# A change to a kernel

A Trainium2 kernel in Tile. Each change is traced through the code before it is run; then its result is given, and at the end why.

## The inputs

From the reference program:

~~~python
D_MODEL = 1024
BATCH = 1
SEQ = 512
DEPTH = 1
D_CONV = D_MODEL // 2
CONV_WIDTH = 31
GROUP_DIM = 64
N_HEADS = 8
N_KV_HEADS = 2
HEAD_DIM = 64
D_ATTN = N_HEADS * HEAD_DIM
D_KV = N_KV_HEADS * HEAD_DIM
WINDOW = 128
BLOCK = 128
D_IN = 2 * D_CONV + D_ATTN + 2 * D_KV
N_GROUPS = 4
EXPERTS_PER_GROUP = 8
N_EXPERTS = N_GROUPS * EXPERTS_PER_GROUP
TOP_K = 2
D_EXPERT = D_MODEL // 4
ALPHA = (2.0 * DEPTH) ** 0.25
BETA = (8.0 * DEPTH) ** -0.25
EPS = 1e-5
NEG_INF = -1e30
kernel_name = "hymba_conformer_swa_sink_hmoe_deepnorm_adaln"
_drawn_inputs = setup_inputs
def setup_inputs(seed: int = 0) -> dict:
    key = jax.random.key(seed)
    ks = jax.random.split(key, 32)
    L, D = DEPTH, D_MODEL
    nrm = lambda k, shp, s: jax.random.normal(k, shp, jnp.float32) * s
    col_scale = jnp.concatenate([
        jnp.full((2 * D_CONV,), BETA), jnp.ones((D_ATTN + D_KV,)), jnp.full((D_KV,), BETA)])
    return {
        "x": nrm(ks[0], (BATCH, SEQ, D), 1.0),
        "c": nrm(ks[1], (BATCH, D), 1.0),
        "w_ada": nrm(ks[2], (L, D, 6 * D), 0.5 * D ** -0.5),
        "b_ada": nrm(ks[3], (L, 6 * D), 0.02),
        "w_in": nrm(ks[4], (L, D, D_IN), D ** -0.5) * col_scale,
        "b_in": nrm(ks[5], (L, D_IN), 0.02),
        "conv_w": nrm(ks[6], (L, CONV_WIDTH, D_CONV), CONV_WIDTH ** -0.5),
        "conv_b": nrm(ks[7], (L, D_CONV), 0.02),
        "conv_ln_g": 1.0 + nrm(ks[8], (L, D_CONV), 0.02),
        "conv_ln_b": nrm(ks[9], (L, D_CONV), 0.02),
        "conv_out_g": 1.0 + nrm(ks[10], (L, D_CONV), 0.02),
        "sinks": nrm(ks[11], (L, N_HEADS), 0.5),
        "attn_out_g": 1.0 + nrm(ks[12], (L, D_ATTN), 0.02),
        "w_out": nrm(ks[13], (L, D_CONV + D_ATTN, D), (D_CONV + D_ATTN) ** -0.5 * BETA),
        "b_out": nrm(ks[14], (L, D), 0.02),
        "ln1_g": 1.0 + nrm(ks[15], (L, D), 0.02),
        "ln1_b": nrm(ks[16], (L, D), 0.02),
        "w_router_group": nrm(ks[17], (L, D, N_GROUPS), D ** -0.5),
        "b_router_group": nrm(ks[18], (L, N_GROUPS), 0.01),
        "w_router_expert": nrm(ks[19], (L, D, N_EXPERTS), D ** -0.5),
        "b_router_expert": nrm(ks[20], (L, N_EXPERTS), 0.01),
        "w_gate": nrm(ks[21], (L, N_EXPERTS, D, D_EXPERT), D ** -0.5 * BETA),
        "w_up": nrm(ks[22], (L, N_EXPERTS, D, D_EXPERT), D ** -0.5 * BETA),
        "w_down": nrm(ks[23], (L, N_EXPERTS, D_EXPERT, D), D_EXPERT ** -0.5 * BETA),
        "ln2_g": 1.0 + nrm(ks[24], (L, D), 0.02),
        "ln2_b": nrm(ks[25], (L, D), 0.02),
    }
def setup_inputs(seed=0):
    import zlib
    import numpy as np
    out = dict(_drawn_inputs(seed))
    spreads = {}
    factors = {'b_ada': 4.806,
     'b_in': 5.545,
     'conv_b': 7.882,
     'conv_ln_g': 8.0,
     'conv_ln_b': 8.0,
     'conv_out_g': 8.0,
     'sinks': 8.0,
     'attn_out_g': 8.0,
     'b_out': 8.0,
     'ln1_g': 2.848,
     'ln1_b': 2.85,
     'w_router_group': 4.556,
     'b_router_group': 8.0,
     'w_router_expert': 4.519,
     'b_router_expert': 8.0,
     'w_gate': 4.15,
     'w_up': 3.991,
     'w_down': 4.012,
     'ln2_g': 2.859,
     'ln2_b': 2.806}
    for name, (base, spread) in spreads.items():
        noise = np.random.default_rng([zlib.crc32(name.encode()), seed]).standard_normal(out[name].shape)
        drawn = base * np.exp(spread * noise) if base else spread * noise
        out[name] = __import__('jax').numpy.asarray(drawn.astype(out[name].dtype))
    for name, factor in factors.items():
        out[name] = (out[name] * factor).astype(out[name].dtype)
    return out
~~~

## The kernel

This version passes the check below. Parts that the changes do not touch are left out, as marked.

~~~python
from contextlib import ExitStack
import concourse.bass as bass
import concourse.tile as tile
from concourse import mybir
from concourse.masks import make_identity
from concourse._compat import with_exitstack
# ... lines 7 to 12 stand in the diff
ALU = mybir.AluOpType
ET = mybir.EngineType
AX = mybir.AxisListType
P = 128
SEQ = 512
D = 1024
NB = 4
KD = 8
NE = 32
FE = 256
DC = 512
TAPS = 31
ALPHA = 2.0 ** 0.25
EPS = 1e-5
BIGN = -1e30
NOSLOT = 4096.0
@with_exitstack
def hymba_block(ctx, tc, x, c, w_ada, b_ada, w_in, b_in, conv_w, conv_b, conv_ln_g, conv_ln_b,
                conv_out_g, sinks, attn_out_g, w_out, b_out, ln1_g, ln1_b, w_rg, b_rg, w_re, b_re,
                w_gate, w_up, w_down, ln2_g, ln2_b, out, dbg=None):
    nc = tc.nc
    x, out = x[0], out[0]
    w_ada, b_ada, w_in, w_out = w_ada[0], b_ada[0], w_in[0], w_out[0]
    w_gate, w_up, w_down = w_gate[0], w_up[0], w_down[0]
    dbg = dbg or {}
    def pool(name, bufs=1, **kw):
        return ctx.enter_context(tc.tile_pool(name=name, bufs=bufs, **kw))
    cst = pool("cst")
    ringW = pool("ringW", NRW)
    ringS = pool("ringS", NRS)
    dram = pool("dram", space=bass.MemoryType.DRAM)
    ps1 = ExitStack()
    ps = ps1.enter_context(tc.tile_pool(name="ps", bufs=1, space=bass.MemoryType.PSUM))
    mid = ExitStack()
    pm_ = mid.enter_context(tc.tile_pool(name="mid", bufs=1))
    p1 = ExitStack()
    ph = p1.enter_context(tc.tile_pool(name="ph", bufs=1, side="right"))
    pc1 = p1.enter_context(tc.tile_pool(name="cst1", bufs=1, side="right"))
    inp = ExitStack()
    pi = inp.enter_context(tc.tile_pool(name="inp", bufs=1, side="right"))
    def psA(name):
        return ps.tile([P, 512], F32, tag="A", name=name, bufs=4)
    def psB(name):
        return ps.tile([P, 512], F32, tag="B", name=name, bufs=2)
    def pstp(name):
        return ps.tile([P, 512], F32, tag="tp", name=name, bufs=2)
    def w4(name, dt=F32):
        return pr.tile([P, D], dt, tag="w4", name=name, bufs=4)
    def k2(name, dt=F32):
        return ph.tile([P, 512], dt, tag="k2", name=name, bufs=3)
    def bcast(ap, n):
        return bass.AP(tensor=ap.tensor, offset=ap.offset, ap=[[0, n]] + [list(a) for a in ap.ap])
    V, S, G = nc.vector, nc.scalar, nc.gpsimd
    class InOrder:
        def matmul(self, *a, **kw):
            return tc.keep_in_program_order(nc.tensor.matmul(*a, **kw))
        def transpose(self, *a, **kw):
            return tc.keep_in_program_order(nc.tensor.transpose(*a, **kw))
    T = InOrder()
    class Ring:
        def __init__(self, pl, n):
            self.pl, self.n, self.todo, self.out, self.end = pl, n, [], 0, 0
        def push(self, key, load):
            self.todo.append((key, load))
            self.pump()
        def pump(self):
            while self.todo and self.out < self.end + self.n:
                key, load = self.todo.pop(0)
                ck[key] = self.pl.tile([P, 2048], F32, tag="ck", name="ck_" + "_".join(map(str, key)))
                load(ck[key])
                self.out += 1
        def done(self, n=1):
            self.end += n
            self.pump()
    ck = {}
    RW, RS = Ring(ringW, NRW), Ring(ringS, NRS)
    stc = k2("stc")[0:24, 0:P]
    stg = k2("stg")[0:64, 0:P]
    V.memset(stg, 0.0)
    xacc = cst.tile([P, NB, D], F32, name="xacc")
# ... lines 93 to 120 left out
    bm = pc1.tile([P, 2, 512], F32, tag="bm", name="bm")
    G.memset(bm, 0.0)
    for s in (1, 2):
        later_load(bm[0:P:32, s - 1, :], b_ada[s * 2048:(s + 1) * 2048].rearrange("(j n) -> j n", j=4))
    sinkb = pc1.tile([P, 8], F32, name="sinkb")
    later_load(sinkb, bcast(sinks[0], P))
    brb = pc1.tile([P, 40], F32, name="brb")
    V.memset(brb[:, 4:8], -3e38)
    later_load(brb[:, 0:4], bcast(b_rg[0], P))
    later_load(brb[:, 8:40], bcast(b_re[0], P))
    wr = pc1.tile([P, KD, 40], F32, name="wr")
    V.memset(wr[:, :, 4:8], 0.0)
    later_load(wr[:, :, 0:4], w_rg[0].rearrange("(p k) g -> p k g", k=KD))
    later_load(wr[:, :, 8:40], w_re[0].rearrange("(p k) g -> p k g", k=KD))
    l1g = cst.tile([P, KD], F32, name="l1g")
    later_load(l1g, ln1_g[0].rearrange("(p k) -> p k", k=KD))
    l1b = cst.tile([P, KD], F32, name="l1b")
    later_load(l1b, ln1_b[0].rearrange("(p k) -> p k", k=KD))
    def load_ada0(i, h):
        def go(t):
            src = w_ada[4 * h * P:4 * (h + 1) * P, 0:2048].rearrange("(kk p) (v q n) -> p kk v q n", kk=4, v=2, q=4)
            tv = t.rearrange("p (kk v n) -> p kk v n", kk=4, v=2)
            for kk in range(4):
                nc.sync.dma_start(tv[:, kk], src[:, kk, :, i, :])
                if i and kk % 2:
                    some(1)
        return go
    def load_in(c0, c1=None):
        def go(t):
            tv = t.rearrange("p (k c) -> p k c", k=KD)
            if c1 is None:
                nc.sync.dma_start(tv, w_in[:, c0:c0 + 256].rearrange("(k p) c -> p k c", p=P))
            else:
                for s, c_ in enumerate((c0, c1)):
                    nc.sync.dma_start(tv[:, :, s * P:(s + 1) * P], w_in[:, c_:c_ + P].rearrange("(k p) c -> p k c", p=P))
        return go
    def load_ada(s, k):
        return lambda t: nc.sync.dma_start(t, w_ada[k * P:(k + 1) * P, s * 2048:(s + 1) * 2048])
    def load_quarter(i):
        cs = slice(i * 256, (i + 1) * 256)
        def load_x():
            nc.sync.dma_start(xacc[:, :, cs], x[:, cs].rearrange("(b p) n -> p b n", p=P))
        if i:
            load_x()
        for h in range(2):
            RS.push(("a0", i, h), load_ada0(i, h))
        if i == 0:
            load_x()
        for g in range(2):
            tv = ck["u", g].rearrange("p (k c) -> p k c", k=KD)[:, 2 * i:2 * i + 2, :]
            nc.sync.dma_start(tv, w_in[cs, g * DC:g * DC + 256].rearrange("(k p) c -> p k c", p=P))
    for g in range(2):
        RW.push(("u", g), lambda t: None)
    load_quarter(0)
    load_quarter(1)
    ident = cst.tile([P, P], F32, name="ident")
    make_identity(nc, ident)
    identb = pc1.tile([P, P], BF, name="identb")
    G.tensor_copy(identb, ident)
    sel = pc1.tile([P, 1], F32, name="sel")
    V.tensor_reduce(sel, ident[:, 0:P:32], axis=AX.X, op=ALU.add)
    bd = pc1.tile([P, P], F32, name="bd")
    V.memset(bd, 0.0)
    V.memset(bd[0:64, 0:64], 1.0 / 64)
    V.memset(bd[64:128, 64:128], 1.0 / 64)
    gsc = pc1.tile([P, 1], F32, name="gsc")
    V.memset(gsc, 1.0)
    V.memset(gsc[0:64, :], 1.0 / ALPHA)
    on512 = pc1.tile([P, P], F32, name="on512")
    V.memset(on512, 1.0 / DC)
    onesb = pc1.tile([P, P], BF, name="onesb")
    V.memset(onesb, 1.0)
    triu = pc1.tile([P, P], BF, name="triu")
    G.affine_select(out=triu, in_=onesb, pattern=[[1, P]], compare_op=ALU.is_gt, fill=0.0,
                    base=0, channel_multiplier=-1)
    maskf = k2("maskf")[:, 0:256]
    V.memset(maskf, 0.0)
    G.affine_select(out=maskf[:, 0:128], in_=maskf[:, 0:128], pattern=[[1, P]],
                    compare_op=ALU.is_gt, fill=BIGN, base=0, channel_multiplier=-1)
    G.affine_select(out=maskf[:, 128:256], in_=maskf[:, 128:256], pattern=[[-1, P]],
# ... lines 201 to 207 stand in the diff
    epst = cst.tile([P, 1], F32, name="epst")
    V.memset(epst, EPS)
    mhalf = cst.tile([P, 1], F32, name="mhalf")
    V.memset(mhalf, -0.5)
    s4 = pc1.tile([P, NB, 2, 4], F32, name="s4")
    V.memset(s4, 1.0)
    for k in range(2):
        G.iota(s4[:, :, k, 0], pattern=[[P, NB]], base=1, channel_multiplier=1, allow_small_or_imprecise_dtypes=True)
    tp = pstp("tp_stc")
    T.transpose(tp[:, 0:24], stc, ident[0:24, 0:24])
    colc = pc1.tile([P, 24], F32, name="colc")
    V.tensor_copy(colc, tp[:, 0:24])
    sil = pc1.tile([P, KD], F32, name="sil")
    S.activation(sil, colc[:, 0:KD], AF.Sigmoid)
    V.tensor_mul(sil, sil, colc[:, 0:KD])
    crep = pc1.tile([P, KD, 32], F32, tag="crep", name="crep")
    V.tensor_copy(crep, sil[:, :, None].to_broadcast([P, KD, 32]))
    bsc1 = pc1.tile([P, KD], F32, name="bsc1")
    V.tensor_scalar(bsc1, colc[:, 16:24], 1.0, None, op0=ALU.add)
    col = pc1.tile([P, 64], F32, name="col")
    cw = pc1.tile([P, NB, 32], F32, name="cw")
    def C(key, i=0, n=1):
        r = rows[key] + i
        return col[:, r:r + n]
    def columns():
        tp = pstp("tp_stg")
        T.transpose(tp[:, 0:64], stg, ident[0:64, 0:64])
        V.tensor_copy(col, tp[:, 0:64])
        tp = pstp("tp_cw")
        for g in range(4):
            T.transpose(tp[:, g * 32:g * 32 + TAPS], cws[:, g * P:(g + 1) * P], ident[:TAPS, :TAPS])
        V.tensor_copy(cw[:, :, 0:TAPS], tp[:, :P].rearrange("p (g t) -> p g t", t=32)[:, :, 0:TAPS])
    xT = ph.tile([P, KD, SEQ], F32, tag="b16", name="xT", bufs=1)
    def x_t(k):
        tp = pstp("tp_x")
        for b in range(NB):
            T.transpose(tp[:, b * P:(b + 1) * P], xacc[:, b, k * P:(k + 1) * P], ident)
        (V.tensor_copy if k % 2 else S.copy)(xT[:, k, :], tp)
    def ada0(acc, i, h):
        t = ck["a0", i, h].rearrange("p (kk n) -> p kk n", kk=4)
        for j in range(4):
            T.matmul(acc[j * 32:(j + 1) * 32, :], crep[:, 4 * h + j, :], t[:, j, :], start=h == 0, stop=h == 1,
                     tile_position=(0, j * 32))
        RS.done()
    sh1 = pc1.tile([P, KD], F32, name="sh1")
    sc1 = pc1.tile([P, KD], F32, name="sc1")
    def finish0(acc, i):
        ms = pi.tile([P, 512], F32, tag="ms0", name="ms0")
        V.tensor_copy(ms, acc)
        pc = pstp("pc0")[:, 0:4]
        for q in range(4):
            T.matmul(pc[:, q:q + 1], ms[:, q * P:(q + 1) * P], sel, start=True, stop=True)
        ks = slice(2 * i, 2 * i + 2)
        V.tensor_add(sc1[:, ks], pc[:, 2:4], bsc1[:, ks])
        V.tensor_add(sh1[:, ks], pc[:, 0:2], colc[:, 8 + 2 * i:10 + 2 * i])
    hh = pi.tile([P, KD, SEQ], F32R, name="hh")
    hl = pi.tile([P, KD, SEQ], F32R, name="hl")
    def h_hi(k):
        if k % 2:
            V.tensor_scalar(hh[:, k, :], xT[:, k, :], sc1[:, k:k + 1], sh1[:, k:k + 1], op0=ALU.mult, op1=ALU.add)
        else:
            S.activation(hh[:, k, :], xT[:, k, :], AF.Identity, bias=sh1[:, k:k + 1], scale=sc1[:, k:k + 1])
    def h_lo(k):
        V.tensor_scalar(xT[:, k, :], xT[:, k, :], sc1[:, k:k + 1], sh1[:, k:k + 1], op0=ALU.mult, op1=ALU.add)
        V.tensor_sub(hl[:, k, :], xT[:, k, :], hh[:, k, :].bitcast(F32))
    vp = pm_.tile([P, 4, 30 + SEQ], F32, name="vp")
    V.memset(vp[:, :, 0:30], 0.0)
    kT = pm_.tile([P, SEQ], F32, name="kT")
    vt = pm_.tile([P, NB, P], F32, name="vt")
    units = []
    def src_u(g, half):
        if g < 2:
            return lambda: [ck["u", half].rearrange("p (k c) -> p k c", k=KD)[:, :, g * P:(g + 1) * P]]
        return lambda: [ck["u", g].rearrange("p (k c) -> p k c", k=KD)[:, :, half * P:(half + 1) * P]]
    def src_q(j):
        return lambda: [ck["q", s].rearrange("p (k c) -> p k c", k=KD)[:, :, j * 64:(j + 1) * 64] for s in range(2)]
    def src_kv(half):
        return lambda: [ck["kv",].rearrange("p (k c) -> p k c", k=KD)[:, :, half * P:(half + 1) * P]]
    def split(u, a):
        srcs = units[u][1]()
        hi, lo = [pi.tile([P, 512], F32R, tag="w2", name=n, bufs=8).rearrange("p (k c) -> p k c", k=4)
# ... lines 289 to 298 left out
    def split4(u, i):
        src = units[u][1]()[0][:, 2 * i:2 * i + 2, :]
        t = pi.tile([P, 512], F32R, tag="w2", name="w4", bufs=8).rearrange("p (s k c) -> p s k c", s=2, k=2)
# ... lines 302 to 315 left out
    def conv_groups(gs):
# ... lines 317 to 323 left out
        def p(g, j):
            if j == 1:
                yps[g] = pm_.tile([P, SEQ], F32, tag="yp", name="yp", bufs=2)
                S.activation(yps[g], vp[:, g, j:j + SEQ], AF.Copy, scale=cw[:, g, j:j + 1])
                return
            t = pm_.tile([P, SEQ], F32, tag="yt", name="yt", bufs=2)
# ... lines 330 to 334 left out
        vtaps.extend(lambda g=g, j=j: v(g, j) for j in vs for g in gs)
        ptaps.extend(lambda g=g, j=j: p(g, j) for j in range(1, NPT + 1) for g in gs)
        ptaps.extend(lambda g=g: m(g) for g in gs)
# ... lines 338 to 341 left out
    held = {}
    def post_ua(g, acc):
        held[g] = acc
    def post_ub(g, acc):
        sg = pm_.tile([P, 512], F32, tag="sg", name="sg", bufs=2)
# ... lines 347 to 358 left out
    def post_v(acc):
        vT = pm_.tile([P, 512], F32, tag="sg", name="vT", bufs=2)
# ... lines 361 to 376 left out
    flat = modd.rearrange("s j n -> s (j n)")
# ... lines 378 to 456 left out
    y = ph.tile([P, KD, SEQ], F32, tag="b16", name="y", bufs=1)
# ... lines 458 to 480 left out
    pr0 = rws.enter_context(tc.tile_pool(name="rows0", bufs=1, side="right", reuse_waits="tile"))
    row = {}
    att = ExitStack()
    pa_ = att.enter_context(tc.tile_pool(name="att", bufs=1, reuse_waits="tile"))
# ... lines 485 to 499 left out
    def rstd(pm, nm, rt=None, bias=epst):
        if rt is None:
            rt = pa_.tile([P, 512], F32, tag="t2", name=nm, bufs=4)
# ... lines 503 to 523 left out
    def maxima(b, h):
        k0 = keys(b)[0]
        if h == 0:
            st_[b, "ex"] = pa_.tile([P, 4, 2, 256], F32, tag="ex", name="ex", bufs=2)
            st_[b, "s"] = [pa_.tile([P, 8], F32, tag=n, name=n, bufs=3) for n in ("nm", "es", "rs")]
# ... lines 529 to 548 left out
    def weights_t(b):
        k0 = keys(b)[0]
        ex = st_[b, "ex"]
        for kt in range(k0, 2):
            for s in range(2):
# ... lines 554 to 556 left out
                pT = pa_.tile([P, 512], F32, tag="pT", name="pT", bufs=4)
                (V.tensor_copy if s or b == 2 else S.copy)(pT, tp)
                st_[b, kt, s] = pT
    def values(b):
# ... lines 561 to 566 left out
        sq = pa_.tile([P, 512], F32, tag="t2", name="sqa", bufs=4)
# ... lines 568 to 586 left out
    def conv_sum(src, eng):
        t = pa_.tile([P, 512], F32, tag="t2", name="cs", bufs=4)
# ... lines 589 to 639 left out
    for t in range(6):
# ... lines 641 to 645 left out
        if t == 0:
            row["g1"] = pr0.tile([P, D], F32, tag="rw", name="rg1")
            nc.sync.dma_start(row["g1"], bcast(flat[0, 0:1024], P))
    sh2 = cst.tile([P, KD], F32, name="sh2")
    sc2 = cst.tile([P, KD], F32, name="sc2")
    nc.sync.dma_start(sh2, flat[0, 1024:2048].rearrange("(p k) -> p k", k=KD))
    nc.sync.dma_start(sc2, flat[1, 0:1024].rearrange("(p k) -> p k", k=KD))
    Gc = cst.tile([P, KD], F32, name="Gc")
    Bc = cst.tile([P, KD], F32, name="Bc")
# ... lines 655 to 683 left out
    row["bo"] = pc1.tile([P, D], F32, tag="bm", name="rbo")
    nc.sync.dma_start(row["bo"], bcast(b_out[0], P))
    for o in (2, 3, 0, 1):
        t = ck["wo", o].rearrange("p (k n) -> p k n", k=2)
        G.tensor_tensor(t, t, row["g1"][:, None, :].to_broadcast([P, 2, D]), op=ALU.mult)
# ... lines 689 to 691 left out
    row["lg"] = pr0.tile([P, D], F32, tag="rw", name="rlg")
    nc.sync.dma_start(row["lg"], bcast(ln1_g[0], P))
    S.activation(row["lg"], row["lg"], AF.Copy, scale=ALPHA)
    wo = [ck["wo", i // 2][:, (i % 2) * D:(i % 2 + 1) * D].rearrange("p (c k) -> p c k", k=KD) for i in range(KD)]
    pr = rws.enter_context(tc.tile_pool(name="rows", bufs=1, side="right", reuse_waits="tile"))
    seq = [ringW] * NRW + [ringS] * (NRS - 4)
    NR0 = len(seq) + NRB + 4
    NR = NR0 + NRC
# ... lines 700 to 702 left out
        t = seq[nck[0] % NR].tile([P, 2048], dt, tag="ck", name=name)
# ... lines 704 to 710 left out
    def load_dn(e, n=1):
        t = echunk(f"dn{e}").rearrange("p (k n) -> p k n", k=2)
        for i in range(n):
            fs = slice(i * D // n, (i + 1) * D // n)
            nc.sync.dma_start(t[:, :, fs], w_down[e].rearrange("(k p) n -> p k n", p=P)[:, :, fs])
        W[e, 2] = t
    def load_rows(srcs):
        t = echunk("rw").rearrange("p (a n) -> p a n", a=2)
        for i, src in enumerate(srcs):
            nc.sync.dma_start(t[:, i, :], bcast(src, P))
# ... lines 721 to 736 left out
    xhd = dram.tile([SEQ, D], F32, name="xhd")
    Aall = pc1.tile([P, NB, 32], BF, name="Aall")
    def small(nm, n, dt=F32):
        return pr.tile([P, n], dt, tag=f"s_{nm}{n}", name=nm, bufs=2 if nm in ("mv", "ve", "nmr", "st", "dd") else 1)
# ... lines 741 to 852 left out
    def gates(bs):
# ... lines 854 to 856 left out
        gs = small("gs", n)
        V.tensor_reduce(gs, dd[:, :, 0:4], axis=AX.X, op=ALU.add)
        es = small("es", n)
        V.tensor_reduce(es, dd[:, :, 4:6], axis=AX.X, op=ALU.add)
        V.tensor_mul(es, es, gs)
# ... lines 862 to 866 left out
    def tables(b):
        L = pr.tile([P, 2, 4, 32], F32R, tag="L", name="L", bufs=2)
        Rs = [k2("R", F32R) for k in range(2)]
        for k in range(2):
            V.tensor_tensor(L[:, k], Eall[:, 2 * b + k, None, :].to_broadcast([P, 4, 32]),
                            s4[:, b, k, :, None].to_broadcast([P, 4, 32]), op=ALU.mult)
            V.tensor_scalar(Rs[k], iota1, rkall[:, 2 * b + k:2 * b + k + 1], None, op0=ALU.is_equal)
# ... lines 874 to 897 left out
    rtt = pc1.tile([P, D], F32, tag="bm", name="rtt")
# ... lines 899 to 937 left out
            mid.close()
            ringB = pool("ringB", NRB, reuse_waits="tile")
            seq += [ringB] * NRB + [ringS] * 4
            emit_loads(NR0 - 4)
            ptab = psB("ptab")
            psl = psA("psl")[:, 0:32]
        moments(b)
    xg0 = [psA("xg0"), psA("xg1")]
    gather0(0, range(4))
    transposed(3, 1)
    gather0(0, range(4, KD))
    logits(3, range(4, KD))
    normal(3)
    choose([3])
    gather0(1)
    gather0(2, range(4))
    rank([3])
    gather0(2, range(4, KD))
    exps(3)
    S.preload_act_table_set("silu_and_others")
    first_slots([3])
    first_rows([3])
    gates([2])
    gather0(3)
    xt0 = cst.tile([P, KD, P], F32, name="xt0")
    for k in range(KD):
        src = xg0[k // 4][:, (k % 4) * P:(k % 4 + 1) * P]
        if k < 4:
            V.tensor_scalar(xt0[:, k, :], src, Gc[:, k:k + 1], Bc[:, k:k + 1], op0=ALU.mult, op1=ALU.add)
        else:
            S.activation(xt0[:, k, :], src, AF.Identity, bias=Bc[:, k:k + 1], scale=Gc[:, k:k + 1])
    emit_loads(NR0)
    for b in range(NB):
        residual1(b)
    for b in range(NB):
        T.matmul(pcn, onesb, Aall[:, b, :], start=b == 0, stop=b == NB - 1, skip_group_check=True)
    cnt = cst.tile([P, 32], I32, name="cnt")
    V.tensor_copy(cnt, pcn)
    done[2] = tables(2)
    gates([3])
    done[3] = tables(3)
    gu0 = psA("gu0")
    def gate_up0(ks):
        for k in ks:
            for j in range(4):
                T.matmul(gu0[j * 32:(j + 1) * 32, :], xt0[:, k, j * 32:(j + 1) * 32], W[8 * j, k // 4][:, :, k % 4, :],
                         start=k == 0, stop=k == KD - 1, tile_position=(0, j * 32))
    ENG = [ET.PE, ET.Activation, ET.DVE, ET.Pool]
    ns = {}
    def count(e, engines):
        return nc.values_load(cnt[0:1, e:e + 1], min_val=0, max_val=SEQ, engines=engines,
                              skip_runtime_bounds_check_because="counts of 512 tokens")
    def counts(q):
        if q < 8:
            ns[q] = [count(8 * j + q, ENG) for j in range(4)]
    gate_up0(range(3))
    tabs(2)
    gate_up0(range(3, 4))
    counts(0)
    tabs(3)
    gate_up0(range(4, 6))
    NS = 8 + 4 * 32
    tk = cst.tile([P, NS], F32, name="tk")
    gt = cst.tile([P, NS], F32, name="gt")
    tk2 = cst.tile([P, 64], F32, name="tk2")
    gt2 = cst.tile([P, 64], F32, name="gt2")
    idx = cst.tile([P, NS], I32, name="idx")
    def index(c0, c1):
        ixa = sxs[:, 528:528 + NS]
        V.tensor_scalar(ixa[:, c0:c1], tk[:, c0:c1], 0.0, NOSLOT, op0=ALU.is_equal, op1=ALU.mult)
        V.scalar_tensor_tensor(idx[:, c0:c1], tk[:, c0:c1], -1.0, ixa[:, c0:c1], op0=ALU.add, op1=ALU.add)
    rws.close()
    p1.close()
    mg = pool("mg", side="right", reuse_waits="tile")
    mo = pool("mo", side="right", reuse_waits="tile")
    xgb = mg.tile([P, D], F32, name="xgb")
    xgx = [mg.tile([P, D], F32, name=f"xgx{i}") for i in range(3)]
    for t in [xgb] + xgx:
        G.memset(t, 0.0)
    def gather(slot, t, r=P):
# ... lines 1018 to 1024 stand in the diff
    V.tensor_copy(tab[:, 0:512], ptab)
    tb2 = tmp[:, 1, 32:288]
    V.tensor_copy(tb2.rearrange("p (i r c) -> p i r c", i=2, r=2),
                  tab[:, 32:288].rearrange("p (i c) -> p i c", i=2)[:, :, None, 0:64].to_broadcast([P, 2, 2, 64]))
    psx = pstp("tp_sx")
    for j in range(4):
        T.transpose(psx[:, j * P:(j + 1) * P], tab[:, 32 + j * P:32 + (j + 1) * P], ident)
    ps2 = pstp("tp_s2")[:, 0:2 * P]
    for i in range(2):
        T.transpose(ps2[:, i * P:(i + 1) * P], tb2[:, i * P:(i + 1) * P], ident)
    gate_up0(range(6, KD))
    V.tensor_copy(sxs[:, 0:512], psx)
    xsl = sxs[:, 0:512].rearrange("p (j a e) -> p j a e", j=4, a=4)
    V.tensor_copy(tk[:, 8:NS].rearrange("p (j e) -> p j e", j=4), xsl[:, :, 0, :])
    V.tensor_copy(tk[:, 0:8], psl[:, 0:8])
    index(0, NS)
    bsl = sxs[:, 512:528]
    V.tensor_copy(bsl, psl[:, 8:24])
    V.tensor_add(gt[:, 0:8], bsl[:, 0:8], bsl[:, 8:16])
    V.tensor_add(gt[:, 8:NS].rearrange("p (j e) -> p j e", j=4), xsl[:, :, 1, :], xsl[:, :, 2, :])
    x2 = tmp[:, 1, 288:480].rearrange("p (i c) -> p i c", i=2)
    V.tensor_copy(x2, ps2.rearrange("p (i c) -> p i c", i=2)[:, :, 0:96])
    V.tensor_copy(tk2.rearrange("p (i e) -> p i e", i=2), x2[:, :, 0:32])
    V.tensor_add(gt2.rearrange("p (i e) -> p i e", i=2), x2[:, :, 32:64], x2[:, :, 64:96])
    a0 = mo.tile([P, FE], F32, tag="ab", name="ab")
    S.activation(a0, gu0[:, 0:FE], AF.Silu)
    V.tensor_mul(a0, a0, gu0[:, FE:2 * FE])
    if "xhd" in dbg:
        nc.sync.dma_start(dbg["xhd"], xhd)
        nc.sync.dma_start(dbg["x1d"].rearrange("(b p) n -> p b n", p=P), xacc)
        nc.sync.dma_start(dbg["tk"], tk)
        nc.sync.dma_start(dbg["gt"], gt)
        nc.sync.dma_start(dbg["cnt"], cnt)
    ps1.close()
# ... lines 1059 to 1070 stand in the diff
        xt = xt0 if nm == "b" else mo.tile([P, D], F32, tag="xtx", name="xtx").rearrange("p (k n) -> p k n", k=KD)[:, :, 0:n]
        xk = xg[0:n].rearrange("t (p k) -> t k p", k=KD)
        for hf in range(2):
            tp = psR("tp_g")
            for q in range(4):
                T.transpose(tp[:, q * n:(q + 1) * n], xk[:, 4 * hf + q, :], ident[0:n, 0:n])
            for q in range(4):
                k = 4 * hf + q
                if q < XTA:
                    S.activation(xt[:, k, :], tp[:, q * n:(q + 1) * n], AF.Identity, bias=Bc[:, k:k + 1],
                                 scale=Gc[:, k:k + 1])
                else:
                    V.tensor_scalar(xt[:, k, :], tp[:, q * n:(q + 1) * n], Gc[:, k:k + 1], Bc[:, k:k + 1],
                                    op0=ALU.mult, op1=ALU.add)
        return xt
    def one_hot(tcol):
        oh = mo.tile([P, SEQ], F32R, tag="oh", name="oh", bufs=NOH)
        V.tensor_scalar(oh, iota1, 1.0, tcol, op0=ALU.add, op1=ALU.is_equal)
        return oh
    def fold(e, eng=G):
# ... lines 1091 to 1101 stand in the diff
            else:
                S.activation(yh, pys[n], AF.Copy, scale=gate)
                V.scalar_tensor_tensor(yl, pys[n], gate, yh.bitcast(F32), op0=ALU.mult, op1=ALU.subtract)
            ys.append((yh, yl))
        return ys
    def add(pc, b, n):
        fs = slice(n * 512, (n + 1) * 512)
        V.tensor_add(xacc[:, b, fs], xacc[:, b, fs], pc)
    def combine(oh, ys):
        for n in range(2):
            pcs = [psR("pc") for b in range(NB)]
            for i in range(2):
                for b, pc in enumerate(pcs):
                    T.matmul(pc, oh[:, b * P:(b + 1) * P], ys[n][i], start=i == 0, stop=i == 1)
            for b, pc in enumerate(pcs):
                add(pc, b, n)
    def extra(slot, e, xt):
        at = mo.tile([P, 2, P], F32, tag="at", name="at", bufs=1)
        oh = one_hot(tk[:, slot:slot + 1])
        def a_t(a, k):
            tp = psR("tp_a")
            T.transpose(tp[:, 0:P], a, ident)
            V.tensor_copy(at[:, k, :], tp[:, 0:P])
        av = mo.tile([P, FE], F32, tag="ab", name="ax")
        gus = [psR("gu0"), psR("gu1")]
        for h in range(2):
            for k in range(KD):
                T.matmul(gus[h][:, 0:FE], xt[:, k, :], W[e, k // 4][:, :, k % 4, h * P:(h + 1) * P],
                         start=k == 0, stop=k == KD - 1)
                if h and k == 4:
                    a_t(a, 0)
            a = av[:, h * P:(h + 1) * P]
            S.activation(a, gus[h][:, 0:P], AF.Silu)
            V.tensor_mul(a, a, gus[h][:, P:FE])
        pys = [psR("py0"), psR("py1")]
        for k in range(2):
            if k:
                a_t(a, 1)
            for n in range(2):
                T.matmul(pys[n], at[:, k, :], W[e, 2][:, k, n * 512:(n + 1) * 512], start=k == 0, stop=k == 1)
        combine(oh, scaled(pys, gt[:, slot:slot + 1], e % 8 not in FOLDED))
    def extra64(slot, e, xt):
        at = mo.tile([P, 2, P], F32, tag="at", name="at", bufs=1)
        oh = one_hot(tk2[:, slot:slot + 1])
        def part(h):
            gp = psR("gp2")
            for k in range(4):
                for i in range(2):
# ... lines 1150 to 1156 stand in the diff
            ag = psR("ag")
            for i in range(2):
                T.matmul(ag[:, i * 64:(i + 1) * 64], gs[:, i * P:(i + 1) * P], sel2, start=True, stop=True)
            a = av[:, h * 64:(h + 1) * 64]
            S.activation(a, ag[:, 0:64], AF.Silu)
            V.tensor_mul(at[:, h, 0:64], a, ag[:, 64:128])
        av = mo.tile([P, FE], F32, tag="ab", name="ax")
        gs0 = part(0)
        gs1 = part(1)
        act(0, gs0)
        act(1, gs1)
        pys = [psR("py0"), psR("py1")]
        for n in range(2):
            for k in range(2):
                T.matmul(pys[n][k * 64:(k + 1) * 64, :], at[:, k, 0:64], W[e, 2][:, k, n * 512:(n + 1) * 512],
                         start=True, stop=True, tile_position=(0, k * 64))
        combine(oh, scaled(pys, gt2[:, slot:slot + 1], e % 8 not in FOLDED))
    places = [(q, j) for q in range(8) for j in order(q)]
    def fetch(i):
        if i >= len(places):
            return
        e = 8 * places[i][1] + places[i][0]
        n = count(e, [ET.Pool])
        with tc.If(n > 32):
            with tc.If(n > 96) as big:
                gather(8 + e, xgx[i % 3])
            with big.Else():
                gather(8 + e, xgx[i % 3], 64)
    def more(q, j):
        e = 8 * j + q
        n = ns[q][j]
        i = places.index((q, j))
        buf = xgx[i % 3]
        def block(b):
            xt = to_xt(buf)
            if b < 3:
                with tc.If(n > 32 + P * (b + 1)):
                    gather(8 + 32 * (b + 1) + e, buf)
            extra(8 + 32 * b + e, e, xt)
            if b < 3:
                with tc.If(n > 32 + P * (b + 1)):
                    blocks(b + 1)
        def blocks(b):
            if b > 1:
                return block(b)
            with tc.If(n > 96 + P * b) as big:
                block(b)
            with big.Else():
                extra64(32 * b + e, e, to_xt(buf, n=64))
        with tc.If(n > 32):
            blocks(0)
        fetch(i + 3)
    def extras(q, js):
        for j in js:
            if q in FOLDED:
                fold(8 * j + q)
            more(q, j)
    def base(q, xt):
        es = [8 * j + q for j in range(4)]
        last = q == 7
        g2 = q not in FOLDED
        gu = pe.tile([P, 512], F32, name="gub") if q else gu0
        def gate_up(ks, js):
            for k in ks:
                for j in js:
                    T.matmul(gu[j * 32:(j + 1) * 32, :], xt[:, k, j * 32:(j + 1) * 32], W[es[j], k // 4][:, :, k % 4, :],
                             start=k == 0, stop=k == KD - 1, tile_position=(0, j * 32))
        def down(py, n, js):
            for k in range(2):
                for j in js:
                    T.matmul(py[j * 32:(j + 1) * 32, :], at[:, k, j * 32:(j + 1) * 32],
                             W[es[j], 2][:, k, n * 512:(n + 1) * 512], start=k == 0, stop=k == 1,
                             tile_position=(0, j * 32))
        if q == 0:
            pass
        elif last:
            for b in range(NB):
                V.scalar_tensor_tensor(xacc[:, b, :], rowc[0], ALPHA, xacc[:, b, :], op0=ALU.mult, op1=ALU.add)
            extras(q, (0, 1))
            gate_up(range(KD), range(3))
            extras(q, (2, 3))
            gate_up(range(KD), [3])
            oh = one_hot(tk[:, q:q + 1])
        else:
            oh = one_hot(tk[:, q:q + 1])
            gate_up(range(4), range(4))
            counts(q + 1)
            gate_up(range(4, KD), range(4))
        a = mo.tile([P, FE], F32, tag="ab", name="ab") if q else a0
        if q:
            S.activation(a, gu[:, 0:FE], AF.Silu)
            V.tensor_mul(a, a, gu[:, FE:2 * FE])
        if q == 0:
            for i in range(3):
                fetch(i)
            gather(1, xgb)
            nxt = None
        elif last:
# ... lines 1255 to 1261 stand in the diff
        V.tensor_copy(at.rearrange("p k t -> p (k t)"), tp[:, 0:2 * P])
        if q == 0:
            more(0, 3)
            oh = one_hot(tk[:, q:q + 1])
        pys = [psR("py") for n in range(2)]
# ... lines 1267 to 1273 stand in the diff
        return nxt, oh, scaled(pys, gt[:, q:q + 1], g2)
    def residual(b, n):
        pc = psR("pc")
        T.matmul(pc, ident, xacc[:, b, n * 512:(n + 1) * 512], start=True, stop=False, skip_group_check=True)
        return pc
    xt = xt0
    for q in range(8):
        if 0 < q < 7:
            gather(q + 1, xgb)
            extras(q, range(4))
        xt, oh, ys = base(q, xt)
        if q < 7:
            combine(oh, ys)
        if q == 0:
            xt = to_xt(xgb, "b")
            extras(0, (2, 1, 0))
            counts(1)
        emit_loads(12 * (q + 1) + NR)
    def f_small(nm, n):
        return mo.tile([P, n], F32, tag=nm, name=nm, bufs=2)
    def f_add(b, n):
        fs = slice(n * 512, (n + 1) * 512)
        G.tensor_tensor(xacc[:, b, fs], xacc[:, b, fs], rowc[2][:, fs], op=ALU.add)
        nc.sync.dma_start(out[b * P:(b + 1) * P, fs], xacc[:, b, fs])
    pcs = xt
    def total(b, n):
        T.matmul(pcs[b][n], oh[:, b * P:(b + 1) * P].bitcast(F32), ys[n], start=False, stop=True, skip_group_check=True)
    for n in range(2):
        total(0, n)
    pcs.append([])
    for n in range(2):
        pcs[1].append(residual(1, n))
        total(1, n)
    for b in range(NB):
        if b >= len(pcs):
            pcs.append([residual(b, n) for n in range(2)])
            for n in range(2):
                total(b, n)
        st = f_small("stf", 12)
        for n in range(2):
            V.bn_stats(st[:, n * 6:(n + 1) * 6], pcs[b][n])
        mv = f_small("mvf", 2)
        V.bn_aggr(mv, st)
        ve = f_small("vef", 1)
        V.tensor_scalar(ve, mv[:, 1:2], EPS, None, op0=ALU.add)
        rst = f_small("rstf", 1)
        if b:
            f_add(b - 1, 0)
        G.tensor_tensor(rst, ve, mhalf, op=ALU.pow)
        if b:
            f_add(b - 1, 1)
        t = xacc[:, b, :]
        for n in range(2):
            fs = slice(n * 512, (n + 1) * 512)
            V.scalar_tensor_tensor(t[:, fs], pcs[b][n], mv[:, 0:1], rowc[1][:, fs], op0=ALU.subtract, op1=ALU.mult)
        if b < NB - 1:
            for n in range(2):
                fs = slice(n * 512, (n + 1) * 512)
                S.activation(t[:, fs], t[:, fs], AF.Copy, scale=rst)
        else:
            for n in range(2):
                fs = slice(n * 512, (n + 1) * 512)
                V.scalar_tensor_tensor(t[:, fs], t[:, fs], rst, rowc[2][:, fs], op0=ALU.mult, op1=ALU.add)
                nc.sync.dma_start(out[b * P:(b + 1) * P, fs], t[:, fs])
TCK = dict(schedule_with_timeline_sim=True)
NPT = 12
VF = (4,) * 8 + (4, 3) * 5 + (0, 0)
PF = (2, 3) * 8 + (2, 2, 2, 2)
NRW = 3
WARM = (512, 256, 512)
UB = 3
# ... lines 1345 to 1351 stand in the diff
_INS = ['x', 'c', 'w_ada', 'b_ada', 'w_in', 'b_in', 'conv_w', 'conv_b', 'conv_ln_g', 'conv_ln_b',
        'conv_out_g', 'sinks', 'attn_out_g', 'w_out', 'b_out', 'ln1_g', 'ln1_b', 'w_router_group',
        'b_router_group', 'w_router_expert', 'b_router_expert', 'w_gate', 'w_up', 'w_down', 'ln2_g', 'ln2_b']
_OUTS = [((1, 512, 1024), 'float32')]
def kernel(**inputs):
    import numpy as _np
    import concourse.bacc as _bacc
    from concourse.bass_utils import run_bass_kernel_spmd as _run
    nc = _bacc.Bacc("TRN2", target_bir_lowering=False, num_devices=1)
    arrays, args = {}, []
    for name in _INS:
        a = _np.ascontiguousarray(inputs[name])
        arrays[f"in_{name}_dram"] = a
        args.append(nc.dram_tensor(f"in_{name}_dram", a.shape, mybir.dt.from_np(a.dtype), kind="ExternalInput").ap())
    for i, (shape, dtype) in enumerate(_OUTS):
        dt = mybir.dt.from_np(_np.dtype(dtype))
        args.append(nc.dram_tensor(f"out_{i}_dram", shape, dt, kind="ExternalOutput").ap())
    with tile.TileContext(nc, **TCK) as tc:
        hymba_block(tc, *args)
    r = _run(nc, [arrays], core_ids=[0])
    return r.results[0]["out_0_dram"]
~~~

## The check

Each version is built for the chip and then run in the instruction-level simulator with its race detector on. The run must end, and the outputs must be finite and agree with the reference within bounds. A version can fail by a data race, a semaphore race, a deadlock, NaN or inf, wrong values, a read of memory that it has not written, or a refusal by the build. The simulator fills memory that was never written with NaN and refuses most reads of bytes that still belong to an earlier tile. Tile gives a tile its slot at its first write; tiles of one tag take their slots in the order in which the code first writes them, while other ready work may be reordered; a deadlock over slots is found when the kernel is built.

## Change 1, to the kernel above

~~~diff
--- before.py
+++ after.py
@@ -7,6 +7,7 @@
 F32 = mybir.dt.float32
 F32R = mybir.dt.float32r
 BF = mybir.dt.bfloat16
+F16 = mybir.dt.float16
 I32 = mybir.dt.int32
 U32 = mybir.dt.uint32
 AF = mybir.ActivationFunctionType
@@ -201,7 +202,7 @@
                     compare_op=ALU.is_ge, fill=BIGN, base=0, channel_multiplier=1)
     maskb = pc1.tile([P, 256], BF, name="maskb")
     G.tensor_copy(maskb, maskf)
-    iota1 = cst.tile([P, 512], F32, name="iota1")
+    iota1 = cst.tile([P, 512], F16, name="iota1")
     G.iota(iota1, pattern=[[1, 512]], base=0, channel_multiplier=0, allow_small_or_imprecise_dtypes=True)
     iota0 = cst.tile([P, 32], F32, name="iota0")
     G.iota(iota0, pattern=[[1, 32]], base=0, channel_multiplier=0, allow_small_or_imprecise_dtypes=True)
@@ -1018,7 +1019,8 @@
         G.indirect_dma_start(out=t[0:r], out_offset=None, in_=xhd,
                              in_offset=bass.IndirectOffsetOnAxis(ap=idx[0:r, slot:slot + 1], axis=0),
                              bounds_check=SEQ - 1, oob_is_err=False)
-    tmp = mo.tile([P, 2, 512], F32, name="gs")
+    g2r = mo.tile([P, D], F32, name="g2r")
+    tmp = g2r.rearrange("p (a n) -> p a n", a=2)
     sxs = mo.tile([P, D], F32, tag="xtx", name="sxs")
     tab = tmp[:, 0:2, :].rearrange("p a n -> p (a n)")[:, 0:544]
     V.memset(tab[:, 512:544], 0.0)
@@ -1059,12 +1061,11 @@
     pe = pool("pe", space=bass.MemoryType.PSUM, reuse_waits="tile")
     def psR(name):
         return pe.tile([P, 512], F32, tag="r", name=name, bufs=7)
-    g2r = mo.tile([P, D], F32, name="g2r")
-    nc.sync.dma_start(g2r, bcast(flat[1, 1024:2048], P))
     if NRC:
         ringC = pool("ringC", NRC, side="right", reuse_waits="tile")
         seq += [ringC] * NRC
     emit_loads(NR)
+    nc.sync.dma_start(g2r, bcast(flat[1, 1024:2048], P))
     sel2 = mo.tile([P, 64], F32, name="sel2")
     V.tensor_add(sel2, ident[:, 0:64], ident[:, 64:128])
     def to_xt(xg, nm="x", n=P):
@@ -1091,11 +1092,13 @@
         eng.tensor_tensor(W[e, 2], W[e, 2], g2r[:, None, :].to_broadcast([P, 2, D]), op=ALU.mult)
     def scaled(pys, gate, g2=False):
         ys = []
+        if g2:
+            tmp = mo.tile([P, D], F32, tag="xtx", name="yg")
         for n in range(2):
             yh = mo.tile([P, 512], F32R, tag="yh", name="yh", bufs=2)
             yl = mo.tile([P, 512], F32R, tag="yl", name="yl", bufs=2)
             if g2:
-                t = tmp[:, n, :]
+                t = tmp[:, n * 512:(n + 1) * 512]
                 V.scalar_tensor_tensor(t, pys[n], gate, g2r[:, n * 512:(n + 1) * 512], op0=ALU.mult, op1=ALU.mult)
                 S.copy(yh, t)
                 V.tensor_sub(yl, t, yh.bitcast(F32))
@@ -1150,7 +1153,7 @@
                     T.matmul(gp[i * 64:(i + 1) * 64, 0:FE], xt[:, 2 * k + i, :],
                              W[e, k // 2][:, :, (2 * k + i) % 4, h * P:(h + 1) * P],
                              start=k == 0, stop=k == 3, tile_position=(0, i * 64))
-            gs = mo.tile([P, FE], F32, tag="gs2", name="gs2", bufs=2)
+            gs = mo.tile([P, 512], F32R, tag="yh", name="gs2", bufs=2).bitcast(F32)[:, 0:FE]
             S.copy(gs, gp[:, 0:FE])
             return gs
         def act(h, gs):
@@ -1255,7 +1258,7 @@
             nxt = [[residual(0, n) for n in range(2)]]
         else:
             nxt = to_xt(xgb, "b")
-        at = mo.tile([P, 2, P], F32, name="atb")
+        at = mo.tile([P, 2, P], F32, tag="at", name="atb", bufs=1)
         tp = psR("tp_a")
         for k in range(2):
             T.transpose(tp[:, k * P:(k + 1) * P], a[:, k * P:(k + 1) * P], ident)
@@ -1267,7 +1270,8 @@
         for n in range(2):
             down(pys[n], n, range(4))
         if last:
-            ys = [tmp[:, n, :] for n in range(2)]
+            tmp = mo.tile([P, D], F32, tag="xtx", name="yg")
+            ys = [tmp[:, n * 512:(n + 1) * 512] for n in range(2)]
             for n in range(2):
                 V.scalar_tensor_tensor(ys[n], pys[n], gt[:, q:q + 1], g2r[:, n * 512:(n + 1) * 512], op0=ALU.mult, op1=ALU.mult)
             return nxt, oh, ys
@@ -1345,7 +1349,7 @@
 UM = 0
 NRS = 5
 NRB = 9
-NRC = 0
+NRC = 1
 NOH = 2
 FOLDED = range(2, 7)
 XTA = 4
~~~

### Trace

**Step 1. The diff in order.**
- `F16` is added, and `iota1` (cst, [P,512]) goes from F32 to F16: 2048 to 1024 bytes per partition.
- The private `tmp` tile "gs" (mo, 4096 bytes) goes. `g2r` is created earlier, and `tmp` becomes its [P,2,512] view.
- The DMA into `g2r` moves below `emit_loads(NR)`.
- `scaled`: the scratch is now a [P,D] tile "yg" of tag "xtx" (one slot).
- `extra64`'s `gs` moves from tag "gs2" (2 x 1024 bytes) to tag "yh" (2 slots of 2048 bytes), through a bitcast.
- `base`'s `at` moves from its own tile "atb" to tag "at", `bufs=1`.
- `base`, last trip: `ys` comes from a "yg" tile of tag "xtx".
- `NRC` goes from 0 to 1: one more chunk of [P,2048] F32, 8192 bytes.

**Step 2. iota1 as F16.** The values are 0 to 511. Integers up to 2048 are exact in fp16. Both printed readers are `V.tensor_scalar` with an SBUF input: `is_equal` against `rkall`, and `iota1 + 1.0` compared with `tcol`. The Trainium skill states that VectorE computes in FP32 internally, so 511 + 1 = 512 compares exactly. A pointer scalar may have its own dtype, so an F32 `tcol` beside an F16 stream is legal. The results land in F32R tiles as before. Readers in the omitted lines cannot be checked.

**Step 3. g2r doubling as tmp.** Does the DMA destroy `tab` too early? Bytes of `g2r` are written first by `V.memset(tab[:, 512:544], 0.0)` and `V.tensor_copy(tab[:, 0:512], ptab)`, then by `tb2` and `x2`. Their last readers are the transposes into `psx` and `ps2`, and the adds `V.tensor_add(gt2..., x2[:, :, 32:64], x2[:, :, 64:96])`. The DMA names the same tile afterwards in program order, so the access history gives it write-after-read waits on all of these. `tb2` at 32:288 and `x2` at 288:480 of row 1 lie in columns 544 to 991, clear of `tab`'s 0 to 543. The first readers of the real row, `scaled` in `base(0)` or in `more(0, 3)`, and `fold` from q = 2, follow the DMA line in the code. This closes.

**Step 4. The local name tmp.** Assigning `tmp` in `scaled` makes it local there. It is read only under `if g2:`, the same condition that assigns it. In `base` it is assigned and read under `if last:`. No unbound read is printed.

**Step 5. Tag "xtx", one slot.** Holders in order are `sxs`, then `xtx` from `to_xt`, then `yg`. Does `yg` need the slot while `xt` still has readers? In `extra`, the last reader of `xt` is `T.matmul(gus[h][:, 0:FE], xt[:, k, :], ...)`. The first write of `yg` needs `pys`, which depends on those gate results. So `xt` is released with no dependence on `yg`. `extra64` has the same shape. In `base`, `nxt` is `xt0` from cst or PSUM tiles, never "xtx". For q = 7, both `extras` calls come before `yg`, which then lives to the last `total`; no later "xtx" tile is printed. `sxs` has its last read in the `gt` and `bsl` lines, before any `to_xt`. This tag closes.

**Step 6. Tag "yh", two slots.** `gs0` and `gs1` take both slots. `act(0, gs0)` and `act(1, gs1)` read them, and then `scaled` wants two `yh`. The `ag` matmuls precede the `pys` matmuls in program order, so both slots come free. An earlier `ys` pair is consumed by `combine` before the next `extra64`. The bitcast keeps 4-byte elements and [:, 0:FE] stays inside 512. This closes.

**Step 7. Tag "at", one slot: base and extra.** `extra` and `extra64` each create `at` with `tag="at", ... bufs=1`; `base` now uses the same single slot. Run the trips.

Middle trip, q = 3: `extras(q, range(4))` runs before `base`. Inside `base`, `V.tensor_copy(at..., tp)` fills the slot, and `down` reads it with no `more` between. That is fine. The last trip, q = 7, also runs its `extras` before `at` is written.

First trip, q = 0: the order is
- `V.tensor_copy(at.rearrange("p k t -> p (k t)"), tp[:, 0:2 * P])`, so `base`'s `at` holds the slot;
- `if q == 0: more(0, 3)`;
- `pys = [psR("py") ...]`, then `down(pys[n], n, range(4))`, whose matmuls read `at[:, k, j * 32:(j + 1) * 32]`.

So `base`'s tile is live across `more(0, 3)`. With j = 3, `more` calls `blocks(0)`, which emits `extra(8 + e, e, ...)` and, in the Else, `extra64`. Both bodies are emitted whatever the runtime count. `extra` writes `V.tensor_copy(at[:, k, :], tp[:, 0:P])` into a new tile of tag "at".

**Step 8. Can anything free that slot in time?** It becomes free only after the eight matmuls of each `down` call. Could the scheduler hoist those above the conditional? `tc.manual_schedule()` makes each engine issue its instructions in the order written, and PE transposes and matmuls of `extra` stand earlier in program order. The conditional is also a discrete unit that outside instructions cannot enter. So `down` waits for the block, whose `at` copy waits for the slot, which waits for `down`. The later matmuls of `extra` read that `at`, so they cannot pass either. The private tile "atb" had kept the two apart. The cycle exists on every schedule.

**Step 9. NRC = 1 and space.** Removed: gs 4096 + gs2 2048 + atb 1024 + iota1 1024 = 8192 bytes; added: 8192. The balance is nil, though the full total cannot be formed from the printed lines. `NR` already includes `NRC`, and `seq += [ringC] * NRC` runs before `emit_loads(NR)`, so the index stays inside the list.

**Step 10. Weighing.** The F16 iota, the shared `g2r`, "xtx" and "yh" close by the lines cited. The single "at" slot does not: in `base(0)` a live tile spans a block that must write another tile of the same tag. This is certain and needs no runtime count, so the expected failure is a slot deadlock found when the kernel is built.

Verdict before the run: it deadlocks (chance of passing: 4 in 100).

### Result

The version deadlocked.

~~~text
DeadlockException: Deadlock detected!
Tile gu17_0_5173 (needed by I-5174, InstDMACopy from kernel.py::710) is waiting for a slot of tag 'ck' of pool 'ringW' (bufs=3); all of that tag's slots are held by dn24_1653, gu24_0_1647, gu24_1_1650.
Tile at_2545 (needed by I-2520, BassTileConditionalBlock from kernel.py::1209) is waiting for a slot of tag 'at' (without tag= or offset=, a tile's tag is its name) of pool 'mo' (bufs=1); all of that tag's slots are held by atb_2515.
If the tiles on a line above must be live at the same time, raise bufs= for their tag or give some of them another tag.
  line 1373, in kernel: with tile.TileContext(nc, **TCK) as tc:
~~~

## Trying a fix

Steps 7 and 8 found this: `atb_2515` holds the one `at` slot of pool `mo`, and `at_2545` in the block I-2520 waits. The `ck` line follows from the stall. The eight `down` matmuls can precede `more(0, 3)`.

~~~diff
--- before.py
+++ after.py
@@ -1264,10 +1264,10 @@
             T.transpose(tp[:, k * P:(k + 1) * P], a[:, k * P:(k + 1) * P], ident)
         V.tensor_copy(at.rearrange("p k t -> p (k t)"), tp[:, 0:2 * P])
+        pys = [psR("py") for n in range(2)]
+        for n in range(2):
+            down(pys[n], n, range(4))
         if q == 0:
             more(0, 3)
             oh = one_hot(tk[:, q:q + 1])
-        pys = [psR("py") for n in range(2)]
-        for n in range(2):
-            down(pys[n], n, range(4))
         if last:
             tmp = mo.tile([P, D], F32, tag="xtx", name="yg")
~~~

The `down` matmuls now read and release `at` before the block writes its own. The two `py` tiles stay live across it, leaving five of seven `r` slots; `extra` needs at most five and `combine` four at once. `scaled` stays after the block, so no `yh`, `yl` or `xtx` tile spans it. SBUF use is unchanged. The remaining risk is a second fault in `ringC` or in omitted lines. Chance of passing: 82 in 100.

The patched version deadlocked.

~~~text
DeadlockException: Deadlock detected!
Tile gu17_0_5173 (needed by I-5174, InstDMACopy from kernel.py::710) is waiting for a slot of tag 'ck' of pool 'ringW' (bufs=3); all of that tag's slots are held by dn24_1653, gu24_0_1647, gu24_1_1650.
Tile tp_g_2541 (needed by I-2538, BassTileConditionalBlock from kernel.py::1209) is waiting for a slot of tag 'r' of pool 'pe' (bufs=7); only 2 of that tag's slots are held (by py_2520, py_2521), but this control-flow block can't start until as many are free as its body uses.
If the tiles on a line above must be live at the same time, raise bufs= for their tag or give some of them another tag.
[cut]
~~~

### A second try, on top of the first

The first try cured the `at` line but its patch fell short: it made a like fault on tag `r`. `py_2520` and `py_2521` are written before `more(0, 3)` and read by `scaled` after it. Pool `pe` has 7 slots of that tag and two are held; five stay free. The message says that the block cannot start until as many are free as its body uses, so counting the tiles live at once was the wrong measure. The `ck` line follows again: `more(0, 3)` is the last reader of expert 24's chunks. A repair must leave no tile of a shared tag live over the block. `scaled` alone cannot move before it, since its `yh` and `yl` tiles would span it. The block belongs after `combine(oh, ys)`, at the head of the other extras of trip 0.

~~~diff
--- before.py
+++ after.py
@@ -1268,5 +1268,4 @@
             down(pys[n], n, range(4))
         if q == 0:
-            more(0, 3)
             oh = one_hot(tk[:, q:q + 1])
         if last:
@@ -1291,5 +1290,5 @@
         if q == 0:
             xt = to_xt(xgb, "b")
-            extras(0, (2, 1, 0))
+            extras(0, (3, 2, 1, 0))
             counts(1)
         emit_loads(12 * (q + 1) + NR)
~~~

Before the block, `combine` has read `oh` and `ys`, `down` has read `at`, and `to_xt` has read its `tp_g` tiles, so `r`, `at`, `ab`, `oh`, `yh`, `yl` and `xtx` can all empty without it. Expert 24 is still visited first and `fetch` keeps its order; 0 is outside `FOLDED`, so `extras` adds no `fold`. No bytes are added. A later fault in `ringC` or in omitted lines could still show. Chance of passing: 85 in 100.

The patched version passed the check.

The run confirms that the lines on tags `at`, `r` and `ck` are gone and that the whole change, with `NRC = 1`, fits; the patched version was not run on a chip. The patch cures the fault. It gives up the early place of `more(0, 3)`, now behind `combine`. A tag of its own for `base`'s `at` would also remove the clash on `at`, for 1024 more bytes per partition. "The eight `down` matmuls" are 2 x 8 = 16. "A repair must leave no tile" is too strong: enough free slots suffice.

## Why change 1 failed

A tag with one slot cannot serve two tiles that are live together; this comes from the code and the first message. Before the change, `base`'s tile had a tag of its own by name, "atb", so the conditional block between its copy and `down` could write tiles of tag "at".

The second message gives the wider rule, for tiles that the block's body is the first to write: a control-flow block cannot start until as many slots of a tag are free as its body uses for them. A count of the tiles live at one moment inside the body is therefore not enough. With `py` tiles held across the block, the five slots left of tag "r" did not satisfy it. At the place after `combine(oh, ys)`, the tiles of `base(0)` on the shared tags have had their last reads.

On a chip. The build stops while the instructions are being ordered, so no program exists and nothing reaches a chip.

The trace in hindsight. Steps 7 and 8 decided it. The byte count of step 9 recounts to 4096 + 2048 + 1024 + 1024 = 8192 removed against 8192 added. The trace did not foresee the 'ringW' line, which is likely secondary: it is gone in the run in which the block could start.

The patched version keeps every line of the change, the single "at" slot included, and it passes; that settles the doubts of steps 2 to 6 for this check. It also closes the space total that step 9 could not form, with no bytes added. The fault on tag "r" was not in the change: the first try brought it in.

To carry over. When a tile is moved onto a shared tag, or a block and a tile's first write or last read change places, list every block emitted between each tile's first write and its last read, the first trip's special branches included, and check that each tag still has enough free slots for the tiles that the block's body is the first to write.
